# A change to a kernel

A Trainium2 kernel in raw Bass for eight cores. Each change is traced through the code before it is run; then its result is given, and at the end why.

## The inputs

From the reference program:

~~~python
D_MODEL = 1024
BATCH = 16
SEQ = 4096
DEPTH = 4
N_META = 16
HEAD_DIM = 64
N_Q_HEADS = D_MODEL // HEAD_DIM
N_KV_HEADS = N_Q_HEADS // 4
GQA_GROUP = N_Q_HEADS // N_KV_HEADS
QKV_WIDTH = (N_Q_HEADS + 2 * N_KV_HEADS) * HEAD_DIM
WINDOW = 128
BLOCK = WINDOW
ROPE_THETA = 10000.0
LRU_WIDTH = D_MODEL
LRU_BLOCKS = 4
LRU_BLOCK_W = LRU_WIDTH // LRU_BLOCKS
CONV_W = 4
LRU_C = 8.0
D_FF = 256 * (-(-(8 * D_MODEL) // (3 * 256)))
N_ATTN_LAYERS = (DEPTH + 1) // 2
N_LRU_LAYERS = DEPTH // 2
ALPHA = (2.0 * DEPTH) ** 0.25
BETA = (8.0 * DEPTH) ** -0.25
LN_EPS = 1e-5
kernel_name = 'hybrid_swa_sink_rglru_deepnorm_meta'
def setup_inputs(seed: int = 0) -> dict:
    key = jax.random.key(seed)
    ks = jax.random.split(key, 20)
    D = D_MODEL
    NA, NL = N_ATTN_LAYERS, N_LRU_LAYERS
    nrm = jax.random.normal
    x = nrm(ks[0], (BATCH, SEQ, D), jnp.float32)
    meta_tokens = nrm(ks[1], (N_META, D), jnp.float32)
    attn_w_qkv = nrm(ks[2], (NA, D, QKV_WIDTH), jnp.float32) * D ** -0.5
    attn_sinks = nrm(ks[3], (NA, N_Q_HEADS), jnp.float32)
    attn_w_o = nrm(ks[4], (NA, N_Q_HEADS * HEAD_DIM, D), jnp.float32) * (N_Q_HEADS * HEAD_DIM) ** -0.5 * BETA
    lru_w_in = nrm(ks[5], (NL, D, 2 * LRU_WIDTH), jnp.float32) * D ** -0.5
    lru_conv_w = nrm(ks[6], (NL, CONV_W, LRU_WIDTH), jnp.float32) * CONV_W ** -0.5
    lru_conv_b = 0.01 * nrm(ks[7], (NL, LRU_WIDTH), jnp.float32)
    lru_w_a = nrm(ks[8], (NL, LRU_BLOCKS, LRU_BLOCK_W, LRU_BLOCK_W), jnp.float32) * LRU_BLOCK_W ** -0.5
    lru_b_a = 0.01 * nrm(ks[9], (NL, LRU_BLOCKS, LRU_BLOCK_W), jnp.float32)
    lru_w_i = nrm(ks[10], (NL, LRU_BLOCKS, LRU_BLOCK_W, LRU_BLOCK_W), jnp.float32) * LRU_BLOCK_W ** -0.5
    lru_b_i = 0.01 * nrm(ks[11], (NL, LRU_BLOCKS, LRU_BLOCK_W), jnp.float32)
    a_c = jax.random.uniform(ks[12], (NL, LRU_WIDTH), jnp.float32, minval=0.9, maxval=0.999)
    a0 = a_c ** (1.0 / LRU_C)
    lru_lambda = jnp.log(a0) - jnp.log1p(-a0)
    lru_w_out = nrm(ks[13], (NL, LRU_WIDTH, D), jnp.float32) * LRU_WIDTH ** -0.5 * BETA
    ffn_w_gate_up = nrm(ks[14], (DEPTH, D, 2 * D_FF), jnp.float32) * D ** -0.5
    ffn_w_down = nrm(ks[15], (DEPTH, D_FF, D), jnp.float32) * D_FF ** -0.5 * BETA
    ln_mix_g = 1.0 + 0.05 * nrm(ks[16], (DEPTH, D), jnp.float32)
    ln_mix_b = 0.05 * nrm(ks[17], (DEPTH, D), jnp.float32)
    ln_ffn_g = 1.0 + 0.05 * nrm(ks[18], (DEPTH, D), jnp.float32)
    ln_ffn_b = 0.05 * nrm(ks[19], (DEPTH, D), jnp.float32)
    return {'x': x, 'meta_tokens': meta_tokens,
            'attn_w_qkv': attn_w_qkv, 'attn_sinks': attn_sinks, 'attn_w_o': attn_w_o,
            'lru_w_in': lru_w_in, 'lru_conv_w': lru_conv_w, 'lru_conv_b': lru_conv_b,
            'lru_w_a': lru_w_a, 'lru_b_a': lru_b_a, 'lru_w_i': lru_w_i, 'lru_b_i': lru_b_i,
            'lru_lambda': lru_lambda, 'lru_w_out': lru_w_out,
            'ffn_w_gate_up': ffn_w_gate_up, 'ffn_w_down': ffn_w_down,
            'ln_mix_g': ln_mix_g, 'ln_mix_b': ln_mix_b, 'ln_ffn_g': ln_ffn_g, 'ln_ffn_b': ln_ffn_b}
~~~

## The kernel

This version passes the check below. Parts that the changes do not touch are left out, as marked.

~~~python
import numpy as np
from contextlib import ExitStack
import concourse.bass as bass
import concourse.mybir as mybir
from concourse.bass_utils import run_bass_kernel_spmd
F32 = mybir.dt.float32
BF16 = mybir.dt.bfloat16
AF = mybir.ActivationFunctionType
ALU = mybir.AluOpType
TNAME = {AF.Tanh: "Tanh", AF.Exp: "Exp", AF.Ln: "Ln", AF.Sqrt: "Sqrt", AF.Gelu_apprx_tanh: "Gelu"}
D = 1024
KC = 8
DFF = 2816
FC = 22
HC = 11
NMETA = 16
DEPTH = 4
NLAY = 4
ALPHA = (2.0 * DEPTH) ** 0.25
EPS = 1e-5
OFF = 4
M0 = OFF
R0 = OFF + NMETA
CH = 512
# ... lines 25 to 30 stand in the diff
    def __init__(self, psum=False):
        self.w = None
        self.r = {}
        self.psum = psum
        self.tw = 0.0
        self.te = ""
        self.tr = {}
class Eng:
    def __init__(self, name, eng, sem):
        self.name, self.eng, self.sem, self.cnt, self.seen = name, eng, sem, 0, {}
        self.t = 0.0
        self.busy = 0.0
class DSem:
    def __init__(self, key, sem):
        self.key, self.sem, self.cnt = key, sem, 0
# ... lines 46 to 54 left out
class Buf:
    def __init__(self, t, nk):
        self.t = t
        self.res = [[Res() for _ in range(NB + 1)] for _ in range(nk)]
    def rs(self, k, c0, c1):
        return [self.res[k][u] for u in units(c0, c1)]
    def rsk(self, ks, c0, c1):
        return [self.res[k][u] for k in ks for u in units(c0, c1)]
# ... lines 63 to 66 left out
class Atom:
    __slots__ = ("en", "items", "preds", "succ", "done", "idx", "filler", "mark", "bank")
    def __init__(self, en, idx, filler):
        self.en, self.idx, self.filler = en, idx, filler
        self.items, self.preds, self.succ = [], set(), []
        self.done, self.mark, self.bank = False, None, None
class Flow:
    def __init__(self, gen):
        self.gen, self.pending, self.lw, self.lr = gen, [], {}, {}
        self.open, self.idx, self.filler = None, 0, False
        self.block, self.ended = None, False
    def new(self, en):
        at = Atom(en, self.idx, self.filler)
        self.idx += 1
        self.pending.append(at)
        return at
    def add(self, at, item):
        at.items.append(item)
        reads, writes = item[1], item[2]
        for r in reads:
            p = self.lw.get(r)
            if p is not None and not p.done and p is not at and p not in at.preds:
                at.preds.add(p)
                p.succ.append(at)
        for w in writes:
            p = self.lw.get(w)
            if p is not None and not p.done and p is not at and p not in at.preds:
                at.preds.add(p)
                p.succ.append(at)
            for p in self.lr.get(w, ()):
                if not p.done and p is not at and p not in at.preds:
                    at.preds.add(p)
                    p.succ.append(at)
        for r in reads:
            q = self.lr.setdefault(r, [])
            if len(q) > 12:
                q[:] = [x for x in q if not x.done]
            q.append(at)
        for w in writes:
            self.lw[w] = at
            self.lr[w] = []
class Sched:
    def __init__(self, nc, es):
        self.nc = nc
        self.es = es
        self.E = {}
        for n, a in [("pe", nc.tensor), ("act", nc.scalar), ("dve", nc.vector), ("pool", nc.gpsimd), ("sp", nc.sync)]:
            self.E[n] = Eng(n, a, es.enter_context(nc.semaphore("s_" + n)))
        self.nds = 0
        self.cur = None
        self.tab = -1
        self.dmat = 0.0
        self.turn = {}
    def dsem(self):
        self.nds += 1
        return DSem("d%d" % self.nds, self.es.enter_context(self.nc.semaphore("d%d" % self.nds)))
    def _deps(self, e, reads, writes):
# ... lines 124 to 139 left out
        for t in best.values():
# ... lines 141 to 144 left out
            e.eng.wait_ge(t[1], t[2])
# ... lines 146 to 155 left out
    def op(self, en, fn, reads=(), writes=(), inc=True, dur=0.7, tab=None, bank=None, glue=False):
        item = (fn, reads, writes, inc, dur, tab, None)
        f = self.cur
        if f is None:
            at = Atom(en, 0, False)
            at.items.append(item)
            self.commit(at)
            return
        at = f.open
        if not (en == "pe" and at is not None and (glue or (at.bank == bank and len(at.items) < 4))):
            at = f.new(en)
            at.bank = bank
        f.open = at if en == "pe" else None
        f.add(at, item)
    def dma(self, qn, ds, parts, reads=(), writes=(), kb=256):
        item = (parts, reads, writes, True, kb, None, ds)
        f = self.cur
        if f is None:
            at = Atom(qn, 0, False)
            at.items.append(item)
            self.commit(at)
            return
        f.open = None
        f.add(f.new(qn), item)
# ... lines 180 to 205 left out
    def estimate(self, at):
# ... lines 207 to 209 left out
        for fn, reads, writes, inc, dur, tab, ds in at.items:
            if ds is not None:
                dur = 0.06 if at.en == "sp" else 1.0
# ... lines 213 to 220 left out
    def commit(self, at):
        e = self.E[at.en] if at.en else None
        last = len(at.items) - 1
        for i, (fn, reads, writes, inc, dur, tab, ds) in enumerate(at.items):
            t = self._when(e, e.t, reads, writes)
            self._deps(e, reads, writes)
            if ds is not None:
                for dst, src in fn:
                    e.eng.dma_start(out=dst, in_=src).then_inc(ds.sem, 16)
# ... lines 230 to 257 left out
        at.done = True
        for x in at.succ:
            x.preds.discard(at)
    def fill(self, f):
        while not f.ended and len(f.pending) < WIN:
            if f.block is not None:
                if self.turn.get(f.block[0], 0) < f.block[1]:
                    return
                f.block = None
# ... lines 267 to 269 left out
            except StopIteration:
                f.ended = True
                v = None
            if v is not None:
                if v[0] == "acquire":
                    f.block = (v[1], v[2])
                elif v[0] == "release":
                    self.marker(v[1])
                    f.filler = False
                else:
                    f.filler = v[1]
# ... lines 281 to 289 stand in the diff
                for at in f.pending:
                    if at.preds:
                        continue
                    if at.mark is not None:
                        self.commit(at)
                        marked = True
                        break
                    t = self.estimate(at)
                    if best is None or t < best[0] - 1e-6:
                        best = (t, at)
            if marked:
                continue
            if best is None:
                assert all(f.ended and not f.pending for f in flows)
                return
            self.commit(best[1])
class Ring:
    def __init__(self, S, slots, scr, scr_r):
        self.S, self.slots, self.scr, self.scr_r = S, slots, scr, scr_r
        self.seq = []
        self.issued = 0
        self.used = 0
    def _issue(self):
        pid, cols, src, cast = self.seq[self.issued]
        t, r, ld, st, cd = self.slots[self.issued % len(self.slots)]
        if cast:
            self.S.dma("pool", cd, src(t), writes=[r], kb=1024)
        else:
            self.S.dma("sp", ld, [(t[:, 0:cols], self.scr[pid, :, 0:cols])], reads=[self.scr_r[pid]], writes=[r], kb=cols // 4)
        self.issued += 1
    def next(self, held=0):
        n = len(self.slots)
        while self.issued < len(self.seq) and self.issued < self.used + n - held:
            self._issue()
        pid, cols, src, cast = self.seq[self.used]
        t, r, ld, st, cd = self.slots[self.used % n]
        self.used += 1
        if cast:
            self.S.dma("sp", st, [(self.scr[pid, :, 0:cols], t[:, 0:cols])], reads=[r], writes=[self.scr_r[pid]], kb=cols // 4)
        return t, r
# ... lines 330 to 351 stand in the diff
    nc = bass.Bass("TRN2", target_bir_lowering=False, dynamic_dma_scratch_size=4096)
    dt = lambda name, shape: nc.dram_tensor(name, shape, F32, kind="ExternalInput").ap()
    hin = dt("hin", [NSEQ, D, T])
    hout = nc.dram_tensor("hout", [NSEQ, D, T], F32, kind="ExternalOutput").ap()
    prm_d = dt("prm", [128, 272])
    cst_d = dt("cst", [128, 1536])
    rope_d = dt("rope", [128, 2, T])
    wgu_d = dt("wgu", [DEPTH, FC, 128, 2048])
# ... lines 360 to 372 left out
        for cols, src in pieces:
# ... lines 374 to 376 left out
    ffn_pieces, mix_pieces = [], []
    for l in range(DEPTH):
# ... lines 379 to 387 left out
        mix_pieces.append(number(ps))
        ffn_pieces.append(number([(2048, flat(wgu_d[l, jj], 2048)) for jj in range(FC)] +
                                 [(HC * 128, flat(wdn_d[l, m, hh], HC * 128)) for m in range(KC) for hh in range(2)]))
    scr = nc.dram_tensor("wscr", [npc[0], 128, SLOT], BF16, kind="Internal").ap()
    scr_r = [Res() for _ in range(npc[0])]
    with ExitStack() as es:
# ... lines 394 to 403 stand in the diff
        mring = Ring(S, [(sb("wm%d" % i, [128, SLOT], BF16), Res(), S.dsem(), S.dsem(), S.dsem()) for i in range(3)], scr, scr_r)
        prm = sb("prm_s", [128, 272])
        prm_r = Res()
        cst = sb("cst_s", [128, 1536], BF16)
        cst_r = Res()
        ident = cst[:, 0:128]
        perm = cst[:, 128:256]
        onesD = cst[:, 256:384]
# ... lines 412 to 414 left out
        drv = sb("drv", [128, 128])
        drv_r = Res()
        sgt = sb("sgt", [128, 2, 512])
        sgt_r = [Res() for _ in range(2)]
        lnz = sb("lnz", [128, 2 * NSEQ, 512])
        lnz_r = [Res() for _ in range(2 * NSEQ)]
        lnst = sb("lnst", [128, 2, 512])
        lnst_r = [Res(), Res()]
        lnsq = sb("lnsq", [128, 4, 512], BF16)
        lnsq_r = [Res() for _ in range(4)]
        xbr = sb("xbr", [128, 4, 512], BF16)
        xbr_r = [Res() for _ in range(4)]
        kcar = sb("kcar", [128, NSEQ, 2, 2, 144], BF16)
        kcar_r = [[[Res(), Res()] for _ in range(2)] for _ in range(NSEQ)]
        vcar = sb("vcar", [128, NSEQ, 2, 2, 256], BF16)
        vcar_r = [[[Res(), Res()] for _ in range(2)] for _ in range(NSEQ)]
        etm = sb("etm", [128, 4, 512], BF16)
        etm_r = [Res() for _ in range(4)]
        hst = sb("hst", [128, NSEQ, 2, KC])
# ... lines 434 to 442 stand in the diff
            for a0, a1, o in aprev[0]:
                if a0 < c1 and a1 > c0:
                    for t in list(o.r.values()) + ([o.w] if o.w is not None else []):
                        x = r.r.get(t[0])
                        if x is None or x[2] < t[2]:
                            r.r[t[0]] = t
                    for k, v in list(o.tr.items()) + [(o.te, o.tw)]:
                        r.tr[k] = max(r.tr.get(k, 0.0), v)
            acur.append((c0, c1, r))
# ... lines 452 to 457 stand in the diff
        lnc = [0] * NSEQ
        lnk = [0] * NSEQ
        def free(ap):
            n = 1
            for x in list(ap.shape)[1:]:
                n *= x
            return n
        def mm(bk, p0, p1, n, lhsT, rhs, start, stop, reads, inc=None, glue=False, dur=None):
            S.op("pe", lambda e: e.matmul(bk[0][p0:p1, 0:n], lhsT, rhs, start=start, stop=stop),
                 reads=reads, writes=[bk[1]], inc=(stop if inc is None else inc),
                 dur=max(n / 2400.0, 0.105) if dur is None else dur, bank=bk[2], glue=glue)
        def actf(out, in_, func, reads, writes, bias=None, scale=None):
            kw = {}
            d = 0.2 + free(out) * 0.00076
            if bias is not None:
                kw["bias"] = bias
                d += 0.0 if isinstance(bias, float) else 0.1
            if scale is not None:
                kw["scale"] = scale
                d += 0.0 if isinstance(scale, float) else 0.1
            tab = TNAME.get(func)
            S.op("act", lambda e: e.activation(out, in_, func, **kw), reads=reads, writes=writes, dur=d, tab=tab)
        def tt(out, a, b, op, reads, writes, eng="dve", rate=0.00122):
            S.op(eng, lambda e: e.tensor_tensor(out, a, b, op), reads=reads, writes=writes,
                 dur=0.07 + free(out) * (rate if eng == "dve" else 0.00245))
        def stt(out, a, sc, b, op0, op1, reads, writes):
            S.op("dve", lambda e: e.scalar_tensor_tensor(out, a, sc, b, op0, op1), reads=reads, writes=writes,
                 dur=0.07 + free(out) * 0.00122)
        def tsc(out, a, s1, s2, op0, op1, reads, writes, eng="dve"):
            if op1 is None:
                S.op(eng, lambda e: e.tensor_scalar(out, a, s1, None, op0), reads=reads, writes=writes,
                     dur=0.12 + free(out) * 0.00122)
            else:
                S.op(eng, lambda e: e.tensor_scalar(out, a, s1, s2, op0, op1), reads=reads, writes=writes,
                     dur=0.12 + free(out) * 0.00127)
        def cpy(out, a, reads, writes):
            S.op("dve", lambda e: e.tensor_copy(out, a), reads=reads, writes=writes, dur=0.07 + free(out) * 0.00122)
        def pcol(i):
            return prm[:, i:i + 1]
# ... lines 497 to 509 left out
        for j in range(2):
            actf(drv[:, 32 + j * 8:40 + j * 8], prm[:, 256 + j * 8:264 + j * 8], AF.Exp, [prm_r], [drv_r])
        S.op("pool", lambda e: e.memset(etm[:, :, :], 0.0), writes=etm_r)
        for s in range(NSEQ):
            for j in range(2):
                S.op("dve", lambda e: e.memset(vcar[:, s, j, :, :], 0.0), writes=vcar_r[s][j])
                S.op("dve", lambda e: e.memset(kcar[:, s, j, :, :], 0.0), writes=kcar_r[s][j])
                S.op("dve", lambda e: e.memset(hst[:, s, j, :], 0.0), writes=hst_r[s][j])
                S.op("dve", lambda e: e.memset(chist[:, s, j, :, :], 0.0), writes=[chist_r[s][j]])
        class Stats:
            def __init__(self, st):
                self.st = st
                self.bm, self.be = st.banks[0], st.banks[1]
                self.q = []
                self.i = 0
            def produced(self, m):
# ... lines 526 to 536 stand in the diff
                    sl = self.q.pop(0)
# ... lines 538 to 545 stand in the diff
            actf(lnst[:, q, 0:n], lnst[:, q, 0:n], AF.Ln, [lnst_r[q]], [lnst_r[q]], bias=eps)
            actf(be[0][:, 0:n], lnst[:, q, 0:n], AF.Exp, [lnst_r[q]], [be[1]], scale=-0.5)
        def ln_s3(st, c0, c1, bm, br, gi, bi, k, want_hb):
            h, hb = st.h, st.hb
            n = c1 - c0
            hr = h.rs(k, c0, c1)
            hbr = hb.rs(k, c0, c1)
            q = 2 * st.s + lnk[st.s] % 2
            lnk[st.s] += 1
            tt(lnz[:, q, 0:n], h.t[:, k, c0:c1], bm[0][:, 0:n], ALU.subtract, hr + [bm[1]], [lnz_r[q]])
            tt(lnz[:, q, 0:n], lnz[:, q, 0:n], br[0][:, 0:n], ALU.mult, [lnz_r[q], br[1]], [lnz_r[q]])
            if want_hb:
                actf(hb.t[:, k, c0:c1], lnz[:, q, 0:n], AF.Identity, [lnz_r[q], prm_r], hbr,
                     bias=pcol(bi + k), scale=pcol(gi + k))
            tsc(h.t[:, k, c0:c1], lnz[:, q, 0:n], pcol(gi + k), pcol(bi + k), ALU.mult, ALU.add,
                [lnz_r[q], prm_r], hr, eng="pool")
        def ln_tail(st, gi, bi, eps, want_hb=True):
            bm, be = st.banks[0], st.banks[1]
            ln_s2(st.s, bm, be, st.c1 - st.c0, eps)
            yield None
# ... lines 566 to 575 stand in the diff
                for (c0, c1) in subs:
                    n = c1 - c0
                    bg, bu = st.bank(), st.bank()
                    for k in range(KC):
                        mm(bg, 0, 128, n, wg[:, k, :], hb.t[:, k, c0:c1], k == 0, k == KC - 1, [r] + hb.rs(k, c0, c1))
                    q = j % 2
                    actf(sgt[:, q, 0:n], bg[0][:, 0:n], AF.Tanh, [bg[1]], [sgt_r[q]], scale=0.5)
                    stt(sgt[:, q, 0:n], sgt[:, q, 0:n], 1.0, bg[0][:, 0:n], ALU.add, ALU.mult,
                        [sgt_r[q], bg[1]], [sgt_r[q]])
                    yield None
                    for k in range(KC):
                        mm(bu, 0, 128, n, wu[:, k, :], hb.t[:, k, c0:c1], k == 0, k == KC - 1, [r] + hb.rs(k, c0, c1))
                    tt(actf_b.t[:, j, c0:c1], sgt[:, q, 0:n], bu[0][:, 0:n], ALU.mult, [sgt_r[q], bu[1]],
                       actf_b.rs(j, c0, c1))
                    yield None
            acc = Stats(st)
            for m in range(KC):
                bks = {}
                for hh in range(2):
                    t, r = fring.next()
                    wd = t[:, 0:HC * 128].rearrange("p (j n) -> p j n", j=HC)
                    for (c0, c1) in subs:
                        n = c1 - c0
                        if hh == 0:
                            bks[c0] = st.bank(2, 4)
                        bk = bks[c0]
                        for jj in range(HC):
                            j = hh * HC + jj
                            mm(bk, 0, 128, n, wd[:, jj, :], actf_b.t[:, j, c0:c1], j == 0, j == FC - 1,
                               [r] + actf_b.rs(j, c0, c1), inc=(jj == HC - 1))
                        if hh == 1:
                            if m == KC - 1 and (c0, c1) == subs[-1]:
                                yield ("release", "F")
                            hr = h.rs(m, c0, c1)
                            stt(h.t[:, m, c0:c1], h.t[:, m, c0:c1], 2.0 * ALPHA, bk[0][:, 0:n], ALU.mult, ALU.add,
                                hr + [bk[1]], hr)
                            acc.produced(m)
                    if hh == 0:
# ... lines 614 to 619 stand in the diff
            subs = [(st.c0, st.c1)]
            acc = Stats(st)
            for m in range(KC):
                if m % 2 == 0:
                    t, r = mring.next()
                    wv = t[:, 0:2048].rearrange("p (k n) -> p k n", k=KC)
                for (c0, c1) in subs:
                    n = c1 - c0
                    mh = m % 2
                    bk = st.bank(2, 4)
                    for k in range(KC):
                        mm(bk, 0, 128, n, wv[:, k, mh * 128:(mh + 1) * 128], hb.t[:, k, c0:c1],
                           k == 0, k == KC - 1, [r] + hb.rs(k, c0, c1))
                    if m == KC - 1 and (c0, c1) == subs[-1]:
                        yield ("release", "M")
                    hr = h.rs(m, c0, c1)
# ... lines 636 to 643 left out
        def attention(st, l, c):
            j = l // 2
            s = st.s
            h, hb = st.h, st.hb
            small, nu = st.meta, st.nu
            CW, CE = 128 * nu, st.c1
            subs = [(st.c0, st.c1)]
            acur = []
# ... lines 652 to 666 left out
            cf, p0, ncol = st.c0, st.p0, st.c1 - st.c0
# ... lines 668 to 685 left out
            for ch in range(10):
# ... lines 687 to 690 left out
                for (c0, c1) in subs:
                    n = c1 - c0
                    bk = st.bank()
# ... lines 694 to 706 left out
            t, r = mring.next()
            wv = t[:, 0:2048].rearrange("p (k n) -> p k n", k=KC)
            for u in ([0] if small else []) + list(range(1, nu + 1)):
                ua, nt = (M0, 16) if u == 0 else (R0 + 128 * (u - 1), 128)
                bk = st.bank()
                for k in range(KC):
                    mm(bk, 0, 128, 256, hb.t[:, k, ua:ua + 128], wv[:, k, :], k == 0, k == KC - 1,
                       [r] + hb.rs(k, ua, ua + 128))
                if pend:
                    rope_b()
                if u == 0:
                    actf(vcar[0:16, s, j, 0, :], bk[0][0:16, 0:256], AF.Copy, [bk[1]], [vcar_r[s][j][0]])
                else:
                    actf(V[:, u - 1, :], bk[0][:, 0:256], AF.Copy, [bk[1]], [V_r[u - 1]])
                yield None
            if small:
# ... lines 723 to 728 stand in the diff
                    g = 2 * pair + half
                    lo, hi = 64 * half, 64 * half + 64
                    vs = slice(g * 64, (g + 1) * 64)
                    kg = [(kcar[lo:hi, s, j, pair, 0:128], kcar_r[s][j], vcar[:, s, j, 0, vs],
                           [vcar_r[s][j][0]], 16, 1 if u == 0 else None)]
                    b = u - 1
                    if b == 0 and c > 0:
                        kg.append((kcar[lo:hi, s, j, pair, 16:144], [kcar_r[s][j][1]],
                                   vcar[:, s, j, 1, vs], [vcar_r[s][j][1]], 128, 0))
                    elif b > 0:
                        kg.append((kT[lo:hi, pair, (b - 1) * 128:b * 128], [kT_r[pair][b - 1]],
                                   V[:, b - 1, vs], [V_r[b - 1]], 128, 0))
                    if u > 0:
                        kg.append((kT[lo:hi, pair, b * 128:(b + 1) * 128], [kT_r[pair][b]],
# ... lines 743 to 750 left out
            def scores(u, pair, kgs):
                ua, nq = geom(u)
                N = 4 * nq
                out = []
                for half in range(2):
                    kap, kres, vap, vres, nk, mk = kgs[half]
                    lo, hi = 64 * half, 64 * half + 64
                    qap = actm.t[lo:hi, 4 * pair:4 * pair + 4, ua:ua + nq]
                    qres = actm.rsk(range(4 * pair, 4 * pair + 4), ua, ua + nq)
                    mm(bs[half], 0, 128, N, kap, qap, True, True, kres + qres, glue=half == 1,
                       dur=0.05 if half else 0.1 + N / 2400.0)
                for half in range(2):
                    kap, kres, vap, vres, nk, mk = kgs[half]
                    if nk == 16:
                        sl = ecnt[0] % 4
                        ecnt[0] += 1
                        E_, Er = etm[:, sl, :], etm_r[sl]
                    else:
                        sl = ecnt[1] % 4
# ... lines 770 to 778 left out
            def pv(u, pair, ex, first, last):
                ua, nq = geom(u)
                N = 4 * nq
# ... lines 782 to 790 left out
            def norm(u, pair):
                ua, nq = geom(u)
                N = 4 * nq
# ... lines 794 to 801 left out
                ores = hb.rsk(range(4 * pair, 4 * pair + 4), ua, ua + nq)
                tt(hb.t[:, 4 * pair:4 * pair + 4, ua:ua + nq],
                   d3, bo[0][:, 0:N].rearrange("p (a b) -> p a b", a=4), ALU.mult,
                   [bo[1], dn_r[q]], ores)
            prev = None
            for u in ([0] if small else []) + list(range(1, nu + 1)):
                for pair in range(2):
                    kgl = keygroups(u, pair)
                    for gi_, kgs in enumerate(kgl):
                        ex = scores(u, pair, kgs)
                        if prev is not None:
                            pv(*prev)
                            if prev[4]:
                                norm(prev[0], prev[1])
                        prev = (u, pair, ex, gi_ == 0, gi_ == len(kgl) - 1)
# ... lines 817 to 823 stand in the diff
            aprev[0] = acur
            yield None
            yield from out_proj(st, l * 32, l * 32 + 8, EPS, 1.0)
        def lru(st, l, c):
            j = l // 2
            s = st.s
            h, hb = st.h, st.hb
            small, nu = st.meta, st.nu
            CW, CE = 128 * nu, st.c1
# ... lines 833 to 844 stand in the diff
                if oc % 2 == 0:
                    t, r = mring.next()
                    wv = t[:, 0:2048].rearrange("p (k n) -> p k n", k=KC)
                cc = oc % 2
                for (c0, c1) in subs:
                    n = c1 - c0
                    bk = st.bank()
                    for k in range(KC):
                        mm(bk, 0, 128, n, wv[:, k, cc * 128:(cc + 1) * 128], hb.t[:, k, c0:c1],
                           k == 0, k == KC - 1, [r] + hb.rs(k, c0, c1))
# ... lines 855 to 865 stand in the diff
            if small:
                for s2 in range(1, NSEQ):
                    cpy(chist[:, s2, j, :, 0:3], actm.t[:, 8:16, R0 - 3:R0], actm.rsk(range(8, 16), R0 - 3, R0), [chist_r[s2][j]])
            cpy(chist[:, s, j, :, 0:3], actm.t[:, 8:16, CE - 3:CE], actm.rsk(range(8, 16), CE - 3, CE), [chist_r[s][j]])
            ta, ra = mring.next()
            ti, ri = mring.next(1)
            wg = [ta[:, 0:2048].rearrange("p (n kk d) -> p n kk d", n=4, kk=2),
                  ti[:, 0:2048].rearrange("p (n kk d) -> p n kk d", n=4, kk=2)]
# ... lines 874 to 885 stand in the diff
                blk, mh = k // 2, k % 2
                br_, bi_ = st.bank(), st.bank()
                for g, bk in enumerate((br_, bi_)):
                    for kk in range(2):
# ... lines 890 to 919 stand in the diff
                    for k in range(4 * kb, 4 * kb + 4):
                        conv(k, c0, c1)
                        yield None
                    for k in range(4 * kb, 4 * kb + 4):
                        gates(k, c0, c1)
                        yield None
                    for kq in range(4):
                        actf(tm[:, 4 + kq, 0:n], tm[:, 4 + kq, 0:n], AF.Sqrt, [tm_r[4 + kq]], [tm_r[4 + kq]],
                             bias=0.25, scale=-0.25)
                    for k in range(4 * kb, 4 * kb + 4):
                        scan(k, c0, c1)
                        yield None
            aprev[0] = acur
            yield None
            yield from out_proj(st, l * 32, l * 32 + 8, EPS, 1.0)
        def load_h(st, c):
            s, c0, c1 = st.s, st.c0, st.c1
            h, hb = st.h, st.hb
            for k in range(KC):
                S.dma("sp", ld_ds[s][k], [(h.t[:, k, c0:c1], hin[s, k * 128:(k + 1) * 128, st.p0:st.p0 + c1 - c0])],
                      writes=h.rs(k, c0, c1))
            yield None
            for k in range(KC):
                actf(hb.t[:, k, c0:c1], h.t[:, k, c0:c1], AF.Copy, h.rs(k, c0, c1), hb.rs(k, c0, c1))
                yield None
        def store_h(st, c):
            s = st.s
            p0 = NMETA + 128 * st.u0
            for k in range(KC):
                S.dma("sp", st_ds[s][k], [(hout[s, k * 128:(k + 1) * 128, p0:p0 + 128 * st.nu], st.h.t[:, k, R0:st.c1])],
                      reads=st.h.rs(k, R0, st.c1))
# ... lines 951 to 983 stand in the diff
                S.E["sp"].eng.wait_ge(st_ds[s][k].sem, st_ds[s][k].cnt)
    return nc
def _consts():
    cst = np.zeros((128, 1536), np.float32)
    cst[:, 0:128] = np.eye(128, dtype=np.float32)
    for m in range(128):
        partner = m + 32 if (m % 64) < 32 else m - 32
        cst[partner, 128 + m] = 1.0
    cst[:, 256:384] = 1.0 / D
# ... lines 993 to 1025 left out
        for tap in range(4):
# ... lines 1027 to 1069 left out
def kernel(**inp):
    x = np.asarray(inp["x"], np.float32)
    B, SEQ, _ = x.shape
    ncores = 8
    NSEQ = B // ncores
    T = NMETA + SEQ
# ... lines 1076 to 1086 left out
        hT, _ = run_layers(hT, shared, grp, NSEQ, SEQ, ncores)
# ... lines 1088 to 1092 left out
~~~

## The check

Each version is built for the chip and then run in the instruction-level simulator with its race detector on. The run must end, and the outputs must be finite and agree with the reference within bounds. A version can fail by a data race, a semaphore race, a deadlock, NaN or inf, wrong values, a read of memory that it has not written, or a refusal by the build. The simulator fills memory that was never written with NaN and refuses most reads of bytes that still belong to an earlier tile.

## Change 1, to the kernel above

~~~diff
--- before.py
+++ after.py
@@ -25,6 +25,9 @@
 NB = CH // 128
 W = R0 + CH
 SLOT = 2048
+def early(i):
+    return i % 5 in (1, 3, 4)
+NY = 5
 ORDER = [0, 4, 1, 5, 2, 6, 3, 7, 8, 12, 9, 13, 10, 14, 11, 15]
 class Res:
     __slots__ = ("w", "r", "psum", "tw", "te", "tr")
@@ -281,9 +284,11 @@
             f.open = None
             self.cur = None
     def run(self, flows):
+        flows = list(flows)
         while True:
             best = None
             marked = False
+            flows = [f for f in flows if not f.ended or any(not a.done for a in f.pending)]
             for f in flows:
                 self.fill(f)
                 f.pending = [a for a in f.pending if not a.done]
@@ -330,22 +335,22 @@
 def split(U, first):
     n = (U * 128 + NMETA + CH - 1) // CH
     sizes = [U // n] * n
-    order = list(range(1, n, 2)) + list(range((n - 1) // 2 * 2, -1, -2)) if first else (
-        list(range(0, n, 2)) + list(range(n // 2 * 2 - 1, 0, -2)))
-    for i in order[:U % n]:
+    for i in range(1, 1 + U % n):
         sizes[i] += 1
     return [(sum(sizes[:i]), sizes[i]) for i in range(n)]
 class Stream:
-    def place(self, c, block):
+    def __init__(self, s, c, block, buf, banks):
+        self.s, self.banks, self.bi = s, banks, 0
+        self.h, self.hb = buf
+        self.lo = 0
         self.u0, self.nu = block
         self.meta = self.s == 0 and c == 0
         self.c0 = M0 if self.meta else R0
         self.c1 = R0 + 128 * self.nu
         self.p0 = 0 if self.meta else NMETA + 128 * self.u0
-    def __init__(self, s, h, hb, banks):
-        self.s, self.h, self.hb, self.banks, self.bi = s, h, hb, banks, 0
     def bank(self, lo=0, hi=4):
         self.bi += 1
+        lo = max(lo, self.lo)
         return self.banks[lo + self.bi % (hi - lo)]
 def build(NSEQ, SEQ, layers):
     T = NMETA + SEQ
@@ -394,10 +399,7 @@
         S = Sched(nc, es)
         sb = lambda name, shape, d=F32: es.enter_context(nc.sbuf_tensor(name, shape, d))
         banks = [(es.enter_context(nc.psum_tensor("ps%d" % i, [128, 512], F32)), Res(True), i) for i in range(8)]
-        streams = []
-        for s in range(NSEQ):
-            streams.append(Stream(s, Buf(sb("h%d" % s, [128, KC, W]), KC), Buf(sb("hb%d" % s, [128, KC, W], BF16), KC),
-                                  banks[4 * s:4 * s + 4]))
+        bufs = [(Buf(sb("h%d" % i, [128, KC, W]), KC), Buf(sb("hb%d" % i, [128, KC, W], BF16), KC)) for i in range(NSEQ + 1)]
         actf_b = Buf(sb("actf", [128, FC, W], BF16), FC)
         actm = Buf(sb("actm", [128, 16, W], BF16), 16)
         fring = Ring(S, [(sb("wf%d" % i, [128, SLOT], BF16), Res(), S.dsem(), S.dsem(), S.dsem()) for i in range(5)], scr, scr_r)
@@ -434,9 +436,7 @@
         hst_r = [[[Res() for _ in range(KC)] for _ in range(2)] for _ in range(NSEQ)]
         chist = sb("chist", [128, NSEQ, 2, KC, 4], BF16)
         chist_r = [[Res() for _ in range(2)] for _ in range(NSEQ)]
-        dg = sb("dg", [128, 4, 1024], BF16)
-        dg_r = [Res() for _ in range(32)]
-        arena = sb("arena", [128, 12288])
+        arena = sb("arena", [128, max(6784, 512 * NY + 6144)])
         aprev = [[]]
         def ares(acur, c0, c1):
             r = Res()
@@ -452,6 +452,8 @@
             return r
         ld_ds = [[S.dsem() for _ in range(KC)] for _ in range(NSEQ)]
         st_ds = [[S.dsem() for _ in range(KC)] for _ in range(NSEQ)]
+        pre = [(S.dsem(), Res()) for _ in range(6)]
+        pre_n = [0]
         c_ds = S.dsem()
         c2_ds = S.dsem()
         rp_ds = S.dsem()
@@ -526,11 +528,22 @@
                 h = self.st.h
                 c0, c1 = self.st.c0, self.st.c1
                 n = c1 - c0
-                sl = 2 * self.st.s + lnc[self.st.s] % 2
+                hr = h.rs(m, c0, c1)
+                z = 2 * self.st.s
+                if m < KC - 2:
+                    actf(lnz[:, z + m % 2, 0:n], h.t[:, m, c0:c1], AF.Square, hr, [lnz_r[z + m % 2]])
+                    if m % 2 == 0:
+                        return
+                sl = z + lnc[self.st.s] % 2
                 lnc[self.st.s] += 1
-                hr = h.rs(m, c0, c1)
-                actf(xbr[:, sl, 0:n], h.t[:, m, c0:c1], AF.Copy, hr, [xbr_r[sl]])
-                actf(lnsq[:, sl, 0:n], h.t[:, m, c0:c1], AF.Square, hr, [lnsq_r[sl]])
+                if m < KC - 2:
+                    tt(xbr[:, sl, 0:n], h.t[:, m - 1, c0:c1], h.t[:, m, c0:c1], ALU.add, h.rs(m - 1, c0, c1) + hr,
+                       [xbr_r[sl]], eng="pool")
+                    tt(lnsq[:, sl, 0:n], lnz[:, z, 0:n], lnz[:, z + 1, 0:n], ALU.add, [lnz_r[z], lnz_r[z + 1]],
+                       [lnsq_r[sl]], eng="pool")
+                else:
+                    actf(xbr[:, sl, 0:n], h.t[:, m, c0:c1], AF.Copy, hr, [xbr_r[sl]])
+                    actf(lnsq[:, sl, 0:n], h.t[:, m, c0:c1], AF.Square, hr, [lnsq_r[sl]])
                 self.q.append(sl)
             def flush(self, keep):
                 while len(self.q) > keep:
@@ -538,8 +551,8 @@
                     i = self.i
                     self.i = i + 1
                     n = self.st.c1 - self.st.c0
-                    mm(self.bm, 0, 128, n, onesD, xbr[:, sl, 0:n], i == 0, i == KC - 1, [xbr_r[sl], cst_r], inc=True)
-                    mm(self.be, 0, 128, n, onesD, lnsq[:, sl, 0:n], i == 0, i == KC - 1, [lnsq_r[sl], cst_r], inc=True)
+                    mm(self.bm, 0, 128, n, onesD, xbr[:, sl, 0:n], i == 0, i == KC // 2, [xbr_r[sl], cst_r], inc=True)
+                    mm(self.be, 0, 128, n, onesD, lnsq[:, sl, 0:n], i == 0, i == KC // 2, [lnsq_r[sl], cst_r], inc=True)
         def ln_s2(q, bm, be, n, eps):
             actf(lnst[:, q, 0:n], bm[0][:, 0:n], AF.Square, [bm[1]], [lnst_r[q]])
             tt(lnst[:, q, 0:n], be[0][:, 0:n], lnst[:, q, 0:n], ALU.subtract, [be[1], lnst_r[q]], [lnst_r[q]])
@@ -566,10 +579,21 @@
             for k in range(KC):
                 ln_s3(st, st.c0, st.c1, bm, be, gi, bi, k, want_hb)
                 yield None
+        def precast(l, i):
+            pid, cols, src = ffn_pieces[l][i]
+            q = pre_n[0] % len(pre)
+            pre_n[0] += 1
+            S.dma("pool", pre[q][0], [(scr[pid, :, 0:cols], ap) for t, ap in src(scr[pid])],
+                  writes=[scr_r[pid], pre[q][1]], kb=1024)
         def ffn(st, l):
             h, hb = st.h, st.hb
             subs = [(st.c0, st.c1)]
+            ahead = []
+            if st.s == NSEQ - 1 and st.u0 == 0 and l < NLAY - 1:
+                ahead = [i for i in range(FC + 2 * KC) if early(i)]
             for j in range(FC):
+                for i in ahead[len(ahead) * j // FC:len(ahead) * (j + 1) // FC]:
+                    precast(l + 1, i)
                 t, r = fring.next()
                 wg = t[:, 0:1024].rearrange("p (k n) -> p k n", k=KC)
                 wu = t[:, 1024:2048].rearrange("p (k n) -> p k n", k=KC)
@@ -614,6 +638,8 @@
                         acc.flush(0)
                     yield None
             acc.flush(0)
+            if l == NLAY - 1:
+                yield ("release", "D%d" % st.s)
             yield None
         def out_proj(st, gi, bi, eps, scale):
             h, hb = st.h, st.hb
@@ -723,6 +749,9 @@
                 for s2 in range(1, NSEQ):
                     cpy(kcar[:, s2, j, :, 0:16], kcar[:, 0, j, :, 0:16], [kcar_r[0][j][0]], [kcar_r[s2][j][0]])
                     cpy(vcar[0:16, s2, j, 0, :], vcar[0:16, 0, j, 0, :], [vcar_r[0][j][0]], [vcar_r[s2][j][0]])
+            if c > 0 and l == 0:
+                yield ("acquire", "T%d" % s, c)
+                st.lo = 0
             def keygroups(u, pair):
                 gs = []
                 for half in range(2):
@@ -817,7 +846,7 @@
                         yield None
             pv(*prev)
             norm(prev[0], prev[1])
-            if c < len(st.blocks) - 1:
+            if c < nblk - 1:
                 actf(kcar[:, s, j, :, 16:144], kT[:, :, CW - 128:CW], AF.Copy,
                      [kT_r[0][nu - 1], kT_r[1][nu - 1]], [kcar_r[s][j][1]])
                 actf(vcar[:, s, j, 1, :], V[:, nu - 1, :], AF.Copy, [V_r[nu - 1]], [vcar_r[s][j][1]])
@@ -833,12 +862,14 @@
             subs = [(st.c0, st.c1)]
             acur = []
             pb = 128 + j * 64
-            y = arena[:, 0:4096].rearrange("p (k n) -> p k n", k=KC)
-            y_r = [ares(acur, 512 * i, 512 * i + 512) for i in range(KC)]
-            yb = arena[:, 4096:5120].bitcast(BF16).rearrange("p (k n) -> p k n", k=4)
-            yb_r = [ares(acur, 4096 + 256 * i, 4352 + 256 * i) for i in range(4)]
-            tm = arena[:, 5120:12288].rearrange("p (s n) -> p s n", s=14)
-            tm_r = [ares(acur, 5120 + 512 * i, 5632 + 512 * i) for i in range(14)]
+            y = arena[:, 0:512 * NY].rearrange("p (k n) -> p k n", k=NY)
+            y_r = [ares(acur, 512 * i, 512 * i + 512) for i in range(NY)]
+            b0 = 512 * NY
+            yb = arena[:, b0:b0 + 1024].bitcast(BF16).rearrange("p (k n) -> p k n", k=4)
+            yb_r = [ares(acur, b0 + 256 * i, b0 + 256 * i + 256) for i in range(4)]
+            b1 = b0 + 1024
+            tm = arena[:, b1:b1 + 5120].rearrange("p (s n) -> p s n", s=10)
+            tm_r = [ares(acur, b1 + 512 * i, b1 + 512 * i + 512) for i in range(10)]
             fc = st.c0
             cpy(actm.t[:, 8:16, fc - 3:fc], chist[:, s, j, :, 0:3], [chist_r[s][j]], actm.rsk(range(8, 16), fc - 3, fc))
             for oc in range(16):
@@ -855,11 +886,6 @@
                     ar = actm.rs(oc, c0, c1)
                     if oc < 8:
                         actf(actm.t[:, oc, c0:c1], bk[0][:, 0:n], AF.Gelu_apprx_tanh, [bk[1]], ar)
-                        if True:
-                            for i4 in range(4):
-                                tap, k4 = i4, oc
-                                tsc(dg[:, tap, k4 * 128:(k4 + 1) * 128], ident, pcol(pb + tap * 8 + k4), None,
-                                    ALU.mult, None, [cst_r, prm_r], [dg_r[8 * tap + k4]])
                     else:
                         cpy(actm.t[:, oc, c0:c1], bk[0][:, 0:n], [bk[1]], ar)
                     yield None
@@ -874,12 +900,13 @@
             tcnt = [0]
             def conv(k, c0, c1):
                 n = c1 - c0
-                bk = st.bank()
-                for tap in range(4):
-                    mm(bk, 0, 128, n, dg[:, tap, k * 128:(k + 1) * 128], actm.t[:, 8 + k, c0 - 3 + tap:c1 - 3 + tap],
-                       tap == 0, tap == 3, [dg_r[8 * tap + k]] + actm.rs(8 + k, c0 - 3, c1))
-                actf(y[:, k, 0:n], bk[0][:, 0:n], AF.Identity, [bk[1], prm_r], [y_r[k]], bias=pcol(pb + 32 + k))
-                tsc(yb[:, k % 4, 0:n], bk[0][:, 0:n], pcol(pb + 32 + k), None, ALU.add, None, [bk[1], prm_r], [yb_r[k % 4]])
+                xr = actm.rs(8 + k, c0 - 3, c1)
+                tsc(y[:, k % NY, 0:n], actm.t[:, 8 + k, c0 - 3:c1 - 3], pcol(pb + k), pcol(pb + 32 + k), ALU.mult, ALU.add,
+                    xr + [prm_r], [y_r[k % NY]])
+                for tap in range(1, 4):
+                    stt(y[:, k % NY, 0:n], actm.t[:, 8 + k, c0 - 3 + tap:c1 - 3 + tap], pcol(pb + tap * 8 + k), y[:, k % NY, 0:n],
+                        ALU.mult, ALU.add, xr + [prm_r, y_r[k % NY]], [y_r[k % NY]])
+                actf(yb[:, k % 4, 0:n], y[:, k % NY, 0:n], AF.Copy, [y_r[k % NY]], [yb_r[k % 4]])
             def gates(k, c0, c1):
                 n = c1 - c0
                 kq = k % 4
@@ -890,30 +917,30 @@
                         yk = (2 * blk + kk) % 4
                         mm(bk, 0, 128, n, wg[g][:, blk, kk, mh * 128:(mh + 1) * 128], yb[:, yk, 0:n],
                            kk == 0, kk == 1, [ra if g == 0 else ri, yb_r[yk]])
-                TH, TI = 8 + (tcnt[0] % 2), 10 + (tcnt[0] % 2)
+                TI = 8 + (tcnt[0] % 2)
                 tcnt[0] += 1
-                actf(tm[:, TH, 0:n], br_[0][:, 0:n], AF.Tanh, [br_[1], drv_r], [tm_r[TH]],
+                actf(tm[:, kq, 0:n], br_[0][:, 0:n], AF.Tanh, [br_[1], drv_r], [tm_r[kq]],
                      bias=drv[:, 64 + j * 8 + k:64 + j * 8 + k + 1], scale=0.5)
                 actf(tm[:, TI, 0:n], bi_[0][:, 0:n], AF.Tanh, [bi_[1], drv_r], [tm_r[TI]],
                      bias=drv[:, 80 + j * 8 + k:80 + j * 8 + k + 1], scale=0.5)
-                actf(tm[:, kq, 0:n], tm[:, TH, 0:n], AF.Exp, [tm_r[TH], drv_r], [tm_r[kq]],
+                actf(tm[:, kq, 0:n], tm[:, kq, 0:n], AF.Exp, [tm_r[kq], drv_r], [tm_r[kq]],
                      bias=drv[:, j * 8 + k:j * 8 + k + 1], scale=drv[:, j * 8 + k:j * 8 + k + 1])
                 tt(tm[:, 4 + kq, 0:n], tm[:, kq, 0:n], tm[:, kq, 0:n], ALU.mult, [tm_r[kq]], [tm_r[4 + kq]], eng="pool")
-                stt(y[:, k, 0:n], tm[:, TI, 0:n], 1.0, y[:, k, 0:n], ALU.add, ALU.mult, [tm_r[TI], y_r[k]], [y_r[k]])
+                stt(y[:, k % NY, 0:n], tm[:, TI, 0:n], 1.0, y[:, k % NY, 0:n], ALU.add, ALU.mult, [tm_r[TI], y_r[k % NY]], [y_r[k % NY]])
             def scan(k, c0, c1):
                 n = c1 - c0
                 kq = k % 4
-                HS = 12 + (k % 2)
-                tt(y[:, k, 0:n], y[:, k, 0:n], tm[:, 4 + kq, 0:n], ALU.mult, [y_r[k], tm_r[4 + kq]], [y_r[k]], eng="pool")
-                S.op("dve", lambda e: e.tensor_tensor_scan(tm[:, HS, 0:n], tm[:, kq, 0:n], y[:, k, 0:n],
+                hs, hs_r = y[:, k % NY, :], y_r[k % NY]
+                tt(y[:, k % NY, 0:n], y[:, k % NY, 0:n], tm[:, 4 + kq, 0:n], ALU.mult, [y_r[k % NY], tm_r[4 + kq]], [y_r[k % NY]], eng="pool")
+                S.op("dve", lambda e: e.tensor_tensor_scan(hs[:, 0:n], tm[:, kq, 0:n], y[:, k % NY, 0:n],
                                                            hst[:, s, j, k:k + 1], ALU.mult, ALU.add),
-                     reads=[tm_r[kq], y_r[k], hst_r[s][j][k]], writes=[tm_r[HS]], dur=0.1 + n * 0.0033)
-                cpy(hst[:, s, j, k:k + 1], tm[:, HS, n - 1:n], [tm_r[HS]], [hst_r[s][j][k]])
+                     reads=[tm_r[kq], y_r[k % NY], hst_r[s][j][k]], writes=[hs_r], dur=0.1 + n * 0.0033)
+                cpy(hst[:, s, j, k:k + 1], hs[:, n - 1:n], [hs_r], [hst_r[s][j][k]])
                 if small:
                     for s2 in range(1, NSEQ):
-                        cpy(hst[:, s2, j, k:k + 1], tm[:, HS, NMETA - 1:NMETA], [tm_r[HS]], [hst_r[s2][j][k]])
-                tt(hb.t[:, k, c0:c1], tm[:, HS, 0:n], actm.t[:, k, c0:c1], ALU.mult,
-                   [tm_r[HS]] + actm.rs(k, c0, c1), hb.rs(k, c0, c1))
+                        cpy(hst[:, s2, j, k:k + 1], hs[:, NMETA - 1:NMETA], [hs_r], [hst_r[s2][j][k]])
+                tt(hb.t[:, k, c0:c1], hs[:, 0:n], actm.t[:, k, c0:c1], ALU.mult,
+                   [hs_r] + actm.rs(k, c0, c1), hb.rs(k, c0, c1))
             for (c0, c1) in sorted(subs):
                 n = c1 - c0
                 for kb in range(2):
@@ -951,33 +978,44 @@
         def tail(st, c, l):
             yield from ln_tail(st, l * 32 + 16, l * 32 + 24, 4.0 * EPS, l < NLAY - 1)
             if l == NLAY - 1:
-                yield None
+                yield ("release", "T%d" % st.s)
                 store_h(st, c)
                 yield None
-        for st in streams:
-            st.blocks = split(SEQ // 128, st.s == 0)
-        jobs = [(c, l) for c in range(len(streams[0].blocks)) for l in range(NLAY)]
+        plan = [split(SEQ // 128, q == 0) for q in range(NSEQ)]
+        nblk = len(plan[0])
         cast = lambda s, c: s == 0 and c == 0
-        for i, (c, l) in enumerate(jobs):
-            for s in range(NSEQ):
-                mring.seq += [p + (cast(s, c),) for p in mix_pieces[l]]
-                fring.seq += [p + (cast(s, c),) for p in ffn_pieces[l]]
-        def sequence(st):
-            for i, (c, l) in enumerate(jobs):
-                if l == 0:
-                    st.place(c, st.blocks[c])
-                    yield from load_h(st, c)
-                yield ("acquire", "M", NSEQ * i + st.s)
+        for c in range(nblk):
+            for l in range(NLAY):
+                for s in range(NSEQ):
+                    mring.seq += [p + (cast(s, c),) for p in mix_pieces[l]]
+                    fring.seq += [p + (cast(s, c) and not (l > 0 and early(i)),) for i, p in enumerate(ffn_pieces[l])]
+        def block(st, c, n):
+            if n > NSEQ:
+                yield ("acquire", "H", n - NSEQ)
+            yield from load_h(st, c)
+            if c > 0:
+                yield ("acquire", "D%d" % st.s, c)
+                st.lo = 2
+            for l in range(NLAY):
+                turn = NSEQ * (c * NLAY + l) + st.s
+                yield ("acquire", "M", turn)
                 if l % 2 == 0:
                     yield from attention(st, l, c)
                 else:
                     yield from lru(st, l, c)
-                yield ("acquire", "F", NSEQ * i + st.s)
+                yield ("acquire", "F", turn)
                 yield ("filler", True)
                 yield from ffn(st, l)
                 yield ("filler", False)
                 yield from tail(st, c, l)
-        S.run([Flow(sequence(st)) for st in streams])
+            yield ("release", "H")
+        flows = []
+        for c in range(nblk):
+            for s in range(NSEQ):
+                n = NSEQ * c + s
+                st = Stream(s, c, plan[s][c], bufs[n % (NSEQ + 1)], banks[4 * s:4 * s + 4])
+                flows.append(Flow(block(st, c, n)))
+        S.run(flows)
         MODEL.append(({n: (e.t, e.busy) for n, e in S.E.items()}, S.dmat))
         for s in range(NSEQ):
             for k in range(KC):
~~~

### Trace

1. The diff, hunk by hunk.
 - `early`, `NY = 5`: constants for pre-casting and for the `y` slots.
 - `run`: drops finished flows; now receives one flow per block.
 - `split`, `Stream`: a Stream per block, with `buf` and `lo`.
 - `bufs`: `NSEQ + 1` = 3 pairs of h and hb, in place of one pair per stream.
 - `dg` is removed; `arena` becomes 8704 fp32.
 - `pre`: six DMA semaphores, each with a Res.
 - `produced`/`flush`: pair sums through `lnz`; 5 matmuls per bank.
 - `precast`: Pool DMAs straight into `scr`.
 - `ffn`, `attention`, `tail`: releases of D and T, acquire of T.
 - `lru`: convolution moves from PE to DVE; `y`, `tm` are re-slotted; the scan runs in place.
 - Driver: flows per (c, s), with H acquired and released. `ld_ds` and `st_ds` stay indexed `[s][k]`.

2. `split`. U = 32, so n = (4096 + 16 + 511) // 512 = 9, base size 3, remainder 5. Blocks 1 to 5 get 4 units, block 0 gets 3, and the sum is 32. The largest width is 512. Block 0 with meta has 384 + 16 = 400 columns. Everything fits W = 532 and a 512-column bank.

3. SBUF space. W = 20 + 512 = 532. Printed bytes per partition: h and hb 3 × (17024 + 8512) = 76608; actf 23408; actm 17024; fring 20480; mring 12288; prm 1088; cst 3072; drv 512; sgt 4096; lnz 8192; lnst 4096; lnsq 4096; xbr 4096; kcar 2304; vcar 4096; etm 4096; hst 128; chist 256; arena 34816. The total is 224752. With 224 KiB and a scratch of 4096, about 225,100 are available, so about 350 are spare if the left-out lines allocate nothing more. The growth over the passing version is 25536 − 8192 − 14336 = 3008. The printed lines fit; lines 412 to 414 are left out.

4. Statistics. m = 0 squares into `lnz[z]` and returns. m = 1 squares into `lnz[z+1]`, and Pool then adds both pairs. Items come at m = 1, 3, 5, 6, 7: five, and `i == KC // 2` = 4 is the last, so start and stop match. Pool operands are all SBUF. Sums over pairs times 1/D give the same mean.

5. Can two blocks of one s interleave on `lnz`, `lnst` and banks 0 and 1? Flow edges exist only within a flow, so commit order across flows must be gated. Block c+1 acquires D, released after `acc.flush(0)` of block c's last ffn, then sets `lo = 2`; `bank()` gives `banks[2 + bi % 2]`. The tail of block c uses banks 0 and 1 and `lnz`. `acquire T` precedes `keygroups`, and `out_proj`, the first printed user of `lnz` in block c+1, comes later. T is released after `ln_tail`. Closed, as far as lines 668 to 706 show.

6. `lru` slots. k = 0..3 use y slots 0..3; k = 4 uses slot 4, and k = 5, 6, 7 use slots 0, 1, 2, after `scan` of k = 0..3 in the same flow, so the Res edges order the reuse. `tm` uses 0–3, 4–7 and 8–9: ten slots. `TH` is folded into `tm[kq]`, and Exp in place reads and writes the same element. The taps read `actm` from c0−3+tap with weights `pcol(pb + tap*8 + k)`, the columns that `dg` used, with the bias added once. `tensor_tensor_scan` writes over its second input at the same index; the data is read before its own result is written.

7. `precast`. Block 1 (s = 1, u0 = 0) at l = 0, 1, 2 casts pieces with i % 5 in {1, 3, 4} of layer l+1, and `cast` is false for those at l > 0. The ring loads them in block 0 of layer l+1; loads prefetched at the end of block 1's ffn follow the precasts in the same flow and read `scr_r[pid]`. Each `pre` semaphore carries a Res in `writes`, so a second DMA on it is ordered behind the first. Closed.

8. Buffer reuse under H. Block n uses `bufs[n % 3]`, last used by n−3. For n = 3, `acquire H 1` needs block 0's release; for n = 4, two releases. For n = 2, `n > NSEQ` is 2 > 2, false, so there is no acquire, and `bufs[2]` is fresh. The data is safe.

9. Which semaphore does that load of n = 2 use? Block 2 is c = 1, s = 0. `load_h` issues `S.dma("sp", ld_ds[s][k], ...)`, so `ld_ds[0][k]`, the eight semaphores of block 0's load. `acquire D` comes only after `yield from load_h`. Nothing printed in `block` holds the load back.

10. Does a dependency hold it? Its `reads` are empty and its `writes` are `h.rs` of `bufs[2]`, whose Res have no writer and no reader. Unlike `pre`, no Res stands for the semaphore. `commit` calls `_deps(e, reads, writes)` and then `dma_start(...).then_inc(ds.sem, 16)`; no wait on `ds` is printed.

11. When is it committed? `run` fills all 18 flows at the start. Flow 0 offers eight SP loads with no predecessors, flow 1 eight more, flow 2 eight more; the SP cost is 0.06 each. The hb copies of block 0 must follow its loads, and the weight stores on SP must follow casting DMAs. A greedy choice by earliest time takes block 2's loads at about 1 µs. The body of `estimate` is partly left out, but no printed edge makes block 2's load wait for block 0's ACT reads.

12. The effect at k = 0. Block 0's load adds 16 to `ld_ds[0][0]`, and block 2's adds 16 more. ACT, copying block 0's `h.t[:, 0, ...]`, waits for 16. With both in flight, some engines of the second load can supply part of the first 16. The Trainium skill's DMA page states this: two DMAs in flight on one semaphore let the earlier wait pass before its data landed, and completion is not FIFO per issuing engine. Being both on SP does not cure it. In the old code the second load on a stream overwrote the same `h`, so it waited for every reader of the first; the third buffer removed that wait.

13. Later blocks. n = 4 reuses `ld_ds[0]` only after two H releases and its dependence on `bufs[1]`, long after block 2's loads are consumed. `st_ds[0]` is next used by block 2's store, far after block 0's. The exposed pair is n = 0 with n = 2, on eight semaphores.

14. Weighing. Arithmetic, slots and bank gating close. The met fault is a wait of 16 on `ld_ds[0][k]` that increments of two unordered loads can meet, right at the kernel's start. Stale values could follow from it, but the race itself would be met first. What remains open is whether left-out lines of `_deps` or `commit` order a reused DMA semaphore; the separate Res kept for `pre` suggests they do not. The forecast is a semaphore race.

Verdict before the run: it fails with a semaphore race (chance of passing: 20 in 100).

### Result

The version failed with a semaphore race.

~~~text
SemaphoreRace: SP (I-105) increments semaphore 129:d25 from 16 to 32 and is not ordered after Activation (I-116)'s wait for it >= 16, which can be met by SP (I-87) (incremented it to 16) and also by this update: on hardware the wait may pass after either.
~~~

## Trying a fix

Step 12 found it. The rings take d1 to d24, so d25 is `ld_ds[0][0]`. SP I-87 is block 0's load at k = 0, I-105 block 2's, and Activation I-116 the copy's wait. The loads need one semaphore set per buffer.

~~~diff
--- before.py
+++ after.py
@@ -451,5 +451,5 @@
             acur.append((c0, c1, r))
             return r
-        ld_ds = [[S.dsem() for _ in range(KC)] for _ in range(NSEQ)]
+        ld_ds = [[S.dsem() for _ in range(KC)] for _ in range(NSEQ + 1)]
         st_ds = [[S.dsem() for _ in range(KC)] for _ in range(NSEQ)]
         pre = [(S.dsem(), Res()) for _ in range(6)]
@@ -960,9 +960,9 @@
             yield None
             yield from out_proj(st, l * 32, l * 32 + 8, EPS, 1.0)
-        def load_h(st, c):
+        def load_h(st, c, b):
             s, c0, c1 = st.s, st.c0, st.c1
             h, hb = st.h, st.hb
             for k in range(KC):
-                S.dma("sp", ld_ds[s][k], [(h.t[:, k, c0:c1], hin[s, k * 128:(k + 1) * 128, st.p0:st.p0 + c1 - c0])],
+                S.dma("sp", ld_ds[b][k], [(h.t[:, k, c0:c1], hin[s, k * 128:(k + 1) * 128, st.p0:st.p0 + c1 - c0])],
                       writes=h.rs(k, c0, c1))
             yield None
@@ -993,5 +993,5 @@
             if n > NSEQ:
                 yield ("acquire", "H", n - NSEQ)
-            yield from load_h(st, c)
+            yield from load_h(st, c, n % (NSEQ + 1))
             if c > 0:
                 yield ("acquire", "D%d" % st.s, c)
~~~

Blocks 0, 1 and 2 now load on separate semaphores. Block 3 returns to set 0, but its load overwrites block 0's `h` and so waits for that block's store and readers. The patch adds eight semaphores and no SBUF; about 70 are printed. Block 2's store stays behind block 3's load on SP through the turns, so `st_ds[0]` can remain. A race or wrong value hidden behind this early stop is the main risk. Chance of passing: 77 in 100.

The patched version passed the check.

The run confirms that one load semaphore set per buffer removes the reported race and that no other check then fails; the patched version was not run on a chip. The patch cures the fault and keeps the third buffer and the early load of block 2, at the price of eight more semaphores. `st_ds[s][k]` is still shared by blocks 0 and 2. Block 3's load waits on SP for block 0's store, and the turns put block 2's store after that load in SP's program order.

## Why change 1 failed

A wait for at least 16 is safe against an uncounted increment only when that increment is ordered after the wait or after the increments counted. The Trainium skill's page "DMA: Bandwidth & Descriptors" shows the harm on a chip: early engine completions of a second DMA can fill the count. In the passing kernel `writes=h.rs(k, c0, c1)` on the same `h` made the next load wait for the copy.

The trace in hindsight. The forecast of a semaphore race was right, and steps 9, 10 and 12 decided it.

Step 8 is false in "`acquire H 1` needs block 0's release": `("release", "H")` carries no block, so any one release serves, and the counter alone does not prove that block 0 is done with its buffer. The patch leaves that gate as it was, and the patched version passed with it.

The 224752 bytes recount correctly, as do the five statistics items and the split of 32.

Step 11's "about 1 µs" was a guess, as `estimate` is partly left out; the result confirms only that the second increment is not ordered after the wait. Step 14's doubt about left-out lines of `_deps` and `commit` is settled: they do not order the reuse. Step 13 closed the reuse by block n = 4, and that of `st_ds[0]`, partly on elapsed time, which orders nothing. For the loads the patch makes this moot, since block 4 now uses set 1.

To carry over. When a change adds a buffer to a rotation, check each DMA semaphore that is still indexed by the old stream, because the wait on the old buffer's readers may be what ordered its reuse. Either index it by the buffer, as the patch does for the loads, or show that the later increment is ordered after the earlier wait or after the increments which that wait counted, as holds for `st_ds`.
